# A change to a kernel

A Trainium2 kernel in Tile for eight cores. Each change is traced through the code before it is run; then its result is given, and at the end why.

## The inputs

From the reference program:

~~~python
D_MODEL = 1024
BATCH = 1
SEQ = 1024
DEPTH = 1
A_GROUPS = 4
A_GROUP_CH = 128
A_CHUNK = 128
A_WIDTH = A_GROUPS * A_GROUP_CH
B_HEADS = 4
B_HEAD_DIM = 128
B_CONV = 4
B_CHUNK = 64
B_WIDTH = B_HEADS * B_HEAD_DIM
C_PATTERNS = ((128, 1), (512, 4), (2048, 16))
C_GROUPS = 3
C_HEADS = 4
C_HEAD_DIM = 128
C_BLOCK = 128
C_WIDTH = C_HEADS * C_HEAD_DIM
C_QK_W = C_GROUPS * C_WIDTH
REL_BUCKETS = 32
REL_MAX_DIST = 2048
N_BRANCH = 3
BRANCH_W = 512
N_IN = 2 * A_WIDTH + 4 * B_WIDTH + 2 * B_HEADS + 2 * C_QK_W + C_WIDTH + N_BRANCH * D_MODEL
MOE_GROUPS = 4
MOE_EXPERTS_PER_GROUP = 8
MOE_EXPERTS = MOE_GROUPS * MOE_EXPERTS_PER_GROUP
MOE_TOPK = 2
MOE_FF = 512
MOE_BLOCK = 128
EPS = 1e-6
kernel_name = 'hybrid_gated_parallel_mixers_hier_moe'
~~~

The reference program's inputs, by name, type and shape, before any split over the cores:

~~~text
x: bfloat16 [1, 1024, 1024]
norm_mix_g: bfloat16 [1, 1024]
w_in: bfloat16 [1, 1024, 9736]
a_ln_g: bfloat16 [1, 512]
a_ln_b: bfloat16 [1, 512]
a_w_s: bfloat16 [1, 4, 128, 128]
a_b_s: bfloat16 [1, 4, 128]
b_conv_w: bfloat16 [1, 4, 1536]
b_a_log: bfloat16 [1, 4]
b_dt_bias: bfloat16 [1, 4]
b_norm_g: bfloat16 [1, 128]
rel_bias: bfloat16 [32, 12]
w_branch: bfloat16 [1, 3, 512, 1024]
w_out: bfloat16 [1, 1024, 1024]
norm_ffn_g: bfloat16 [1, 1024]
w_group: bfloat16 [1, 1024, 4]
w_expert: bfloat16 [1, 1024, 32]
w1: bfloat16 [1, 32, 1024, 512]
w3: bfloat16 [1, 32, 1024, 512]
w2: bfloat16 [1, 32, 512, 1024]
final_norm_g: bfloat16 [1024]
~~~

## The kernel

This version passes the check below. Parts that the changes do not touch are left out, as marked.

~~~python
import math
import ml_dtypes
import numpy as np
import concourse.bass as bass
from concourse import mybir
F = mybir.dt.float32
BF = mybir.dt.bfloat16
H = mybir.dt.float16
FR = mybir.dt.float32r
A = mybir.ActivationFunctionType
OP = mybir.AluOpType
AX = mybir.AxisListType
RG = [list(range(8))]
NEG = -30000.0
BIG = 1.0e30
def input_shard_spec():
    r8 = ("core_a", "core_b", "hbm")
    return {
        "w1": (None, r8, None, None),
        "w3": (None, r8, None, None),
        "w2": (None, r8, None, None),
    }
def _bucket(dist):
    n = np.maximum(dist, 0)
    large = 16 + (np.log(np.maximum(n, 1) / 16) / math.log(2048 / 16) * 16).astype(np.int32)
    large = np.minimum(large, 31)
    return np.where(n < 16, n, large).astype(np.int32)
def _bias_table():
    tab = np.zeros((2, 33, 4, 640), np.float32)
    delta = 511 - np.arange(640)
    for p in range(2):
        for a in range(4):
            if a == 0:
                d = 2 * delta
                ok = (d >= 0) & (d <= 128)
            elif a == 1:
                d = 2 * delta + 2 * p - 1
                ok = (d >= 0) & (d <= 128)
            elif a == 2:
                d = 2 * delta
                ok = (d >= 0) & (d % 4 == 0) & (d // 4 <= 128)
            else:
                d = 2 * delta
                ok = (d >= 0) & (d % 16 == 0) & (d // 16 <= 128)
            bk = _bucket(np.clip(d, 0, None))
            for b in range(32):
                tab[p, b, a] = (ok & (bk == b)).astype(np.float32)
            tab[p, 32, a] = np.where(ok, 0.0, NEG)
    return tab.reshape(2, 33, 4 * 640)
def _consts():
    i = np.arange(128)
    same = (i[:, None] // 64) == (i[None, :] // 64)
    ident = np.eye(128)
    uincl = same & (i[:, None] <= i[None, :])
    tri = i[:, None] < i[None, :]
    incl_t = uincl
    strict = same & (i[None, :] < i[:, None])
    strict_t = same & (i[:, None] < i[None, :])
    bd = (i[:, None] // 16) == (i[None, :] // 16)
    rows = [
        ident,
        tri,
        np.ones((128, 128)),
        np.tile(i[None, :] + 1, (128, 1)),
        uincl,
        same,
        np.where(incl_t, 0.0, -BIG),
        np.where(strict, 0.0, BIG),
        strict_t,
        bd,
        (i[:, None] <= i[None, :]),
    ]
    return np.stack([np.asarray(r, np.float32) for r in rows], 1)
NCON = 11
RB0 = 60 * 1024
RC0 = RB0 + 76 * 1024
NBYTES = {F: 4, BF: 2, H: 2, FR: 4, mybir.dt.int32: 4}
class Region:
    def __init__(self, pool, base):
        self.pool, self.top, self.tags = pool, base, {}
    def reserve(self, key, size, bufs=1):
        self.tags[key] = [self.top, size, bufs, 0]
        self.top += size * bufs
    def tile(self, shape, dt, name=None, tag=None, bufs=1, size=None):
        n = NBYTES[dt]
        for d in shape[1:]:
            n *= d
        key = tag or name
        if key not in self.tags:
            slot = (max(n, size or 0) + 63) // 64 * 64
            self.tags[key] = [self.top, slot, bufs, 0]
            self.top += slot * bufs
        ent = self.tags[key]
        base, slot, bufs, cnt = ent
        assert n <= slot, (name, n, slot)
        ent[3] += 1
        return self.pool.tile(shape, dt, name=name, tag="%s_%d" % (key, cnt), offset=base + cnt % bufs * slot)
NC0 = 4
(C_ID, C_TRI, C_ONE, C_IOTA) = range(4)
(C_U, C_SAME, C_MT, C_MP, C_ST, C_BD, C_LEQ) = range(7)
def kernel(tc, ins, outs):
    nc = tc.nc
    V, S, G, T, Y = nc.vector, nc.scalar, nc.gpsimd, nc.tensor, nc.sync
    x = ins["x"][0]
    w_in = ins["w_in"][0]
    out = outs[0][0]
    pid = Y.partition_id()
    hh = pid // 2
    pp = pid % 2
    vpid = V.partition_id()
    spid = S.partition_id()
    tpid = T.partition_id()
    con_d = nc.inline_tensor(_consts(), name="con_d")
    percore = np.zeros((8, 128, 4), np.float32)
    for r in range(8):
        percore[r, :, 0] = r & 1
        percore[r, :, 1] = 1 - (r & 1)
        percore[r, :64, 2] = 1.0
        percore[r, 64:, 3] = 1.0
    rcn = np.zeros((128, 8, 4, 3), np.float16)
    rcn[..., 0] = (np.arange(128)[:, None] + 128 * np.arange(8)[None, :])[:, :, None]
    rcn[..., 1] = 1
    rc_d = nc.inline_tensor(rcn, name="rc_d")
    c2n = np.zeros((128, 2), np.float32)
    c2n[:, 0] = 1024 + np.arange(128)
    c2n[:, 1] = -c2n[:, 0]
    c2_d = nc.inline_tensor(c2n, name="c2_d")
    per_d = nc.inline_tensor(percore, name="per_d")
    idb_d = nc.inline_tensor(np.eye(128, dtype=ml_dtypes.bfloat16), name="idb_d")
    bt_d = nc.inline_tensor(_bias_table().astype(ml_dtypes.bfloat16), name="bt_d")
    scr = nc.dram_tensor("bias_scr", [4, 128, 640], BF)
    def mm(o, l, r, start=True, stop=True, chk=False):
        return T.matmul(o, l, r, start=start, stop=stop, skip_group_check=chk)
    def rsqrt_col(dst, src, eps):
        G.tensor_scalar(dst, src, eps, None, OP.add)
        n = dst.shape[0]
        G.tensor_tensor(dst, dst, neghalf[:n, 0:1].to_broadcast(list(dst.shape)), OP.pow)
    from contextlib import ExitStack
    with ExitStack() as es:
        p0 = es.enter_context(tc.sbuf_pool(name="p0", bufs=1))
        ps = [es.enter_context(tc.psum_pool(name="ps", bufs=1))]
        def pj(shape=(128, 512), dt=F, name="pj"):
            return ps[0].tile(list(shape), dt, tag="pj", bufs=3, name=name)
        def sm(shape=(128, 512), dt=F, name="sm"):
            return ps[0].tile(list(shape), dt, tag="sm", bufs=3, name=name)
        def ga(shape=(128, 512), dt=F, name="ga"):
            return ps[0].tile(list(shape), dt, tag="ga", bufs=2, name=name)
        pm_ = es.enter_context(tc.sbuf_pool(name="pm", bufs=1))
        pA = Region(pm_, 0)
        hc = pA.tile([128, 8, 1024], H, tag="hc", name="hc")
        p1 = Region(pm_, RB0)
        pc = Region(pm_, RC0)
        for t_, z_, b_ in (
            ("s0", 2048, 1), ("s1", 2048, 1), ("s2", 2048, 1), ("s3", 2048, 1),
            ("NN", 1024, 1), ("Xn", 1024, 2), ("XTn", 1024, 2), ("rt", 2048, 2),
        ):
            p1.reserve(t_, z_, b_)
        xB = [p1.tile([128, 1024], BF, name="xB%d" % n, tag="s%d" % n) for n in range(4)]
        for n in range(4):
            Y.dma_start(out=xB[n][:], in_=x[bass.ds(pp * 512 + n * 128, 128), :])
        identb = p0.tile([128, 128], BF, name="identb")
        S.dma_start(out=identb[:], in_=idb_d[:])
        xh = p1.tile([16, 1024], BF, tag="sa2", name="xh")
        S.dma_start(out=xh[:], in_=x[bass.ds(spid % 2 * 496, 16), :])
        con = p0.tile([128, NC0, 128], F, name="con")
        Y.dma_start(out=con[:, 0, :], in_=con_d[:][:, 0, :])
        gm = p0.tile([128, 8], BF, name="gm")
        Y.dma_start(out=gm[:], in_=ins["norm_mix_g"][0].rearrange("(k p) -> p k", p=128))
        per = p0.tile([128, 4], F, name="per")
        Y.dma_start(out=per[:], in_=per_d[:][bass.ds(pid, 1)].rearrange("o a b -> (o a) b"))
        cnm = p1.tile([128, NCON - NC0, 128], F, name="cnm")
        wB = p1.tile([128, 4, 8, 128], BF, tag="wB", name="wB")
        wBv = w_in[:, 1024:3072].rearrange("(k p) (j h c) -> p j k h c", p=128, j=4, h=4)
        wba8 = p1.tile([128, 8, 8], BF, name="wba8")
        def load_wB(j):
            Y.dma_start(
                out=wB[:, j], in_=wBv[:, j, :, bass.ds(hh, 1), :].rearrange("p k o c -> p k (o c)")
            )
        load_wB(1)
        load_wB(0)
        Y.dma_start(out=wba8[:], in_=w_in[:, 3072:3080].rearrange("(k p) c -> p k c", p=128))
        cwb = p1.tile([128, 3, 4], BF, name="cwb")
        cwv = ins["b_conv_w"][0].rearrange("q (j h c) -> c j h q", j=3, h=4)
        def load_cw(j):
            Y.dma_start(out=cwb[:, j, :], in_=cwv[:, j, bass.ds(hh, 1), :].rearrange("c o q -> c (o q)"))
        load_cw(1)
        load_cw(0)
        load_wB(2)
        load_cw(2)
        Y.dma_start(out=cnm[:], in_=con_d[:][:, NC0:NCON, :])
        sc8 = p0.tile([128, 2, 4], BF, name="sc8")
        Y.dma_start(out=sc8[:, 0, :], in_=ins["b_a_log"][0:1, :].to_broadcast([128, 4]))
        Y.dma_start(out=sc8[:, 1, :], in_=ins["b_dt_bias"][0:1, :].to_broadcast([128, 4]))
        load_wB(3)
        Y.dma_start(out=con[:, 1:NC0, :], in_=con_d[:][:, 1:NC0, :])
        ngb = p0.tile([128, 1], BF, name="ngb")
        Y.dma_start(out=ngb[:], in_=ins["b_norm_g"][0].rearrange("(p o) -> p o", o=1))
        wvu = [pA.tile([128, 8, 512], BF, tag="wst", bufs=4, name="wvu%d" % q) for q in range(2)]
        wCa = pA.tile([128, 4, 8, 128], BF, tag="wst", bufs=4, name="wCa")
        wCb = pA.tile([128, 4, 8, 128], BF, tag="wst", bufs=4, name="wCb")
        wC = [wCa[:, j] for j in range(4)] + [wCb[:, j] for j in range(3)]
        wCq = w_in[:, 3080:6152].rearrange("(k p) (g h c) -> p g k h c", p=128, g=6, h=4)
        wCv = w_in[:, 6152:6664].rearrange("(k p) (h c) -> p k h c", p=128, h=4)
        for q, c0 in enumerate((512, 0)):
            lastw = Y.dma_start(out=wvu[q][:], in_=w_in[:, c0:c0 + 512].rearrange("(k p) c -> p k c", p=128))
        def load_wC():
          nonlocal lastw
          grd0 = p0.tile([1, 16], H, name="grd0")
          with tc.issue_after(lastw.ins):
            lastw = Y.dma_start(out=grd0[:], in_=ohn[0:1, 0, 0:16])
          with tc.issue_after(lastw.ins):
           for j in range(6):
            Y.dma_start(out=wC[j], in_=wCq[:, j, :, bass.ds(hh, 1), :].rearrange("p k o c -> p k (o c)"))
           Y.dma_start(out=wC[6], in_=wCv[:, :, bass.ds(hh, 1), :].rearrange("p k o c -> p k (o c)"))
        yd = [nc.dram_tensor("yd%d" % q, [1152, 512], BF) for q in range(2)]
        hd = nc.dram_tensor("h2_all", [1024, 1024], BF)
        rbb = pc.tile([32, 12], BF, name="rbb")
        Y.dma_start(out=rbb[:], in_=ins["rel_bias"][:, :])
        btab = pc.tile([33, 4, 640], BF, tag="lg", bufs=2, name="btab", size=5632)
        Y.dma_start(out=btab[:].rearrange("p a c -> p (a c)"), in_=bt_d[:][bass.ds(pp, 1)].rearrange("o a b -> (o a) b"))
        neghalf = p0.tile([128, 1], F, name="neghalf")
        V.memset(neghalf[:], -0.5)
        epst = p0.tile([128, 1], F, name="epst")
        V.memset(epst[:], 4e-6)
        ident = con[:, C_ID, :]
        gmf = p0.tile([128, 8], F, name="gmf")
        V.tensor_copy(gmf[:], gm[:])
        onesf = p0.tile([128, 128], F, name="onesf")
        G.memset(onesf[:], 1.0)
        onesr = p0.tile([128, 128], FR, name="onesr")
# ... lines 231 to 233 left out
        hi = p1.tile([128, 8, 528], BF, tag="hi", name="hi")
        lo = p1.tile([128, 8, 528], BF, tag="lo", name="lo")
        ss5 = p0.tile([128, 5], F, name="ss5")
        V.memset(ss5[:], 1.0)
        jnk = [p1.tile([128, 1024], BF, name="jnk%d" % q, tag="sq", bufs=2) for q in range(2)]
        pxt = [t(shape=(128, 2, 512), dt=BF, name="pxt") for t in (pj, pj, pj, sm)]
        def stat(n):
            if n % 2:
                V.tensor_tensor_reduce(
                    out=jnk[1][:], in0=xB[n][:], in1=xB[n][:], scale=1.0 / 1024, scalar=0.0,
                    op0=OP.mult, op1=OP.add, accum_out=ss5[:, n:n + 1],
                )
            else:
                S.activation(jnk[0][:], xB[n][:], A.Square, scale=1.0 / 32, accum_out=ss5[:, n:n + 1])
# ... lines 248 to 265 left out
        rs5 = p0.tile([128, 5], F, name="rs5")
        G.tensor_tensor(rs5[:], ss5[:], neghalf[:, 0:1].to_broadcast([128, 5]), OP.pow)
        ssh = p0.tile([16, 1], F, name="ssh")
# ... lines 269 to 272 left out
        rsb = p1.tile([128, 528], F, name="rsb")
# ... lines 274 to 277 left out
        ohi = pc.tile([128, 8, 128], BF, name="ohi")
        olo = pc.tile([128, 8, 128], BF, name="olo")
        ohn = pc.tile([128, 8, 128], H, name="ohn")
# ... lines 281 to 286 left out
        phs = p1.tile([128, 8, 16], F, tag="xh", name="phs")
# ... lines 288 to 290 left out
        rso = p0.tile([128, 2], F, name="rso")
        with tc.issue_after(anc.ins):
            V.tensor_copy(rso[:, 0:1], rs5[:, bass.ds(vh, 1)])
            V.tensor_scalar(rso[:, 1:2], rso[:, 0:1], 0.5, None, OP.mult)
        with tc.collective(replica_groups=RG, shared_outs=[hc[:]], sems=1) as cc:
            (rv,) = cc.sems
            inc = cc.remote_dma_broadcast_einops(
                hc[:], ohn[:].rearrange("p k f -> p (k f)"), remote_sem=rv, repeat="R p f -> S p R f"
            )
            cc.wait_inc(rv, inc, acquire=[hc[:]])
        load_wC()
        cw = p1.tile([128, 3, 4], F, name="cw")
        with tc.issue_after(anc.ins):
            V.tensor_copy(cw[:, 0:2], cwb[:, 0:2])
        wba = p1.tile([128, 8, 2], BF, name="wba")
# ... lines 306 to 310 left out
        ab = p0.tile([128, 2], F, name="ab")
# ... lines 312 to 314 left out
        silu2 = p1.tile([128, 3, 512], F, name="silu2")
        zs = p1.tile([128, 512], F, name="zs")
        def b_proj(js, ps_):
            prs_ = [ps_(name="pr") for j in js]
            for k in range(8):
                for j, pr in zip(js, prs_):
                    mm(pr[:], wB[:, j, k, :], hi[:, k, 16:528], k == 0, False)
                    mm(pr[:], wB[:, j, k, :], lo[:, k, 16:528], False, k == 7)
            return prs_
        def b_conv(j, pr):
            prh = sm((128, 16), name="prh")
# ... lines 326 to 328 left out
            raw = p1.tile([128, 528], F, tag="raw", bufs=2, name="raw")
# ... lines 330 to 335 left out
            acc = p1.tile([128, 512], F, tag="acc", bufs=2, name="acc")
# ... lines 337 to 341 left out
            th = p1.tile([128, 512], F, tag="th", bufs=2, name="th")
# ... lines 343 to 353 left out
        pbs = p1.tile([128, 4, 2], F, name="pbs")
        V.tensor_tensor(pbs[:], pba[:], rs5[:, 0:4].unsqueeze(2).to_broadcast([128, 4, 2]), OP.mult)
        sp = p1.tile([128, 4], F, name="sp")
        S.activation(sp[:], pbs[:, :, 1], A.Softplus, bias=ab[:, 1:2])
        ea = p1.tile([128, 1], F, name="ea")
        S.activation(ea[:], ab[:, 0:1], A.Exp)
        gg = p1.tile([128, 4], F, name="gg")
        V.tensor_scalar(gg[:], sp[:], ea[:], -1.0, OP.mult, OP.mult)
        be = p1.tile([128, 4], F, name="be")
# ... lines 363 to 367 left out
        for j in (1, 0):
            sq = p1.tile([128, 512], FR, tag="sq", bufs=2, name="sq")
# ... lines 370 to 372 left out
            rts[j] = p1.tile([128, 512], F, tag="rt", bufs=2, name="rt")
# ... lines 374 to 380 left out
        def blk(ap, n):
            return ap[:, n * 128:(n + 1) * 128]
        pgc = sm((128, 2, 4), name="pgc")
        mm(pgc[:, 0, :], cnm[:, C_U, :], gg[:])
        mm(pgc[:, 1, :], cnm[:, C_SAME, :], gg[:])
        gc = p1.tile([128, 4], F, name="gc")
        V.tensor_copy(gc[:], pgc[:, 0, :])
        ed = p1.tile([128, 4], F, name="ed")
        V.tensor_tensor(ed[:], pgc[:, 1, :], gc[:], OP.subtract)
        S.activation(ed[:], ed[:], A.Exp)
        egc = p1.tile([128, 4], F, name="egc")
# ... lines 392 to 395 left out
        DT = p1.tile([128, 512], F, tag="raw", bufs=2, name="DT")
        DN = p1.tile([128, 512], F, tag="raw", bufs=2, name="DN")
# ... lines 398 to 402 left out
        qd = p1.tile([128, 512], F, tag="sa2", name="qd")
# ... lines 404 to 408 left out
        egl = p1.tile([128, 8], F, name="egl")
# ... lines 410 to 413 left out
        bm = p1.tile([128, 512], F, tag="th", bufs=2, name="bm")
# ... lines 415 to 423 left out
        L = p1.tile([128, 512], F, tag="s0", name="L")
        for n in range(4):
            lastL = V.scalar_tensor_tensor(blk(L, n), blk(pkk, n), be[:, n:n + 1], blk(DN, n), OP.mult, OP.mult)
        LT = p1.tile([128, 512], F, tag="s1", name="LT")
# ... lines 428 to 432 left out
        at = p1.tile([128, 512], F, tag="th", bufs=2, name="at")
        V.scalar_tensor_tensor(at[:], pkq[:], 128.0 ** -0.5, DT[:], OP.mult, OP.mult)
        def v4(ap):
            return ap.rearrange("p (n c) -> p n c", n=4)
        bdb = cnm[:, C_BD:C_BD + 1, :].to_broadcast([128, 4, 128])
        id4 = con[:, C_ID:C_ID + 1, :].to_broadcast([128, 4, 128])
        X = p1.tile([128, 512], H, tag="s2", name="X")
        XT = p1.tile([128, 512], H, tag="s3", name="XT")
        V.tensor_tensor(v4(X[:]), v4(L[:]), bdb, OP.mult)
        V.tensor_tensor(v4(XT[:]), v4(LT[:]), bdb, OP.mult)
        NN = p1.tile([128, 512], H, name="NN")
        G.tensor_tensor(NN[:], L[:], X[:], OP.subtract)
        R = p1.tile([128, 512], H, tag="acc", bufs=2, name="R")
        V.tensor_tensor(v4(R[:]), id4, v4(XT[:]), OP.subtract)
        def sqmm(l, r, name):
            p = sm(name=name)
            for n in range(4):
                mm(blk(p, n), blk(l, n), blk(r, n))
            return p
        def h16(tag, name):
            return p1.tile([128, 512], H, tag=tag, bufs=2, name=name)
        Xp, XTp = X, XT
        for rnd in range(3):
            pa = sqmm(XTp, Xp, "pa")
            Xn = h16("Xn", "Xn")
            S.activation(Xn[:], pa[:], A.Copy)
            if rnd < 2:
                pb = sqmm(Xp, XTp, "pb")
# ... lines 461 to 463 left out
            Rn = p1.tile([128, 512], H, tag="acc", bufs=2, name="Rn")
            V.tensor_tensor(Rn[:], R[:], prr[:], OP.add)
            R = Rn
# ... lines 467 to 470 left out
        QT = h16("XTn", "QT")
        S.activation(QT[:], pq1[:], A.Copy)
        pq0 = sqmm(R, NN, "pq0")
        Q = h16("Xn", "Q")
# ... lines 475 to 478 left out
        ZT = h16("Xn", "ZT")
# ... lines 480 to 487 left out
        th = p1.tile([128, 512], F, tag="sq", bufs=2, name="thz")
# ... lines 489 to 492 left out
        ng = p1.tile([128, 1], F, name="ng")
# ... lines 494 to 501 left out
        big1 = p1.tile([128, 2, 4, 256], F, tag="hi", name="big1")
        big2 = p1.tile([128, 2, 4, 256], F, tag="lo", name="big2")
        big3 = p1.tile([128, 2, 8, 128], F, tag="wB", name="big3")
# ... lines 505 to 507 left out
        bh = p1.tile([128, 4], F, name="bh")
        V.tensor_scalar(bh[:], be[:], 0.5, None, OP.mult)
        bg = p1.tile([128, 4], F, name="bg")
# ... lines 511 to 516 left out
        def pairs(lhs, rhs_, out_):
            for half in range(2):
                py = sm((128, 2, 256), name="py")
                for q in range(2):
                    n = half * 2 + q
                    mm(py[:, q, :], blk(lhs, n), rhs_[:, n, :])
                out_(slice(half * 2, half * 2 + 2), py)
        rh16 = p1.tile([128, 4, 256], H, tag="rt", bufs=2, name="rh16")
        yy16 = p1.tile([128, 4, 256], H, tag="rt", bufs=2, name="yy16")
        V.tensor_copy(rh16[:, 0:2], rhs[:, 0:2])
        G.tensor_copy(rh16[:, 2:4], rhs[:, 2:4])
        def to16(hs, py):
            (S.activation(yy16[:, hs, :], py[:], A.Copy) if hs.start else V.tensor_copy(yy16[:, hs, :], py[:]))
        def first(hs, py):
            V.tensor_copy(ya_[:, hs, :], py[:])
            G.tensor_tensor(y0[:, hs, :], rhs[:, hs, :], ya_[:, hs, :], OP.subtract)
        def resid(hs, py):
            V.tensor_tensor(rh16[:, hs, :], y0[:, hs, :], py[:], OP.subtract)
        def correct(hs, py):
            V.tensor_tensor(ya_[:, hs, :], ya_[:, hs, :], py[:], OP.add)
# ... lines 537 to 553 left out
        st = p1.tile([128, 9, 128], F, tag="silu2", name="st")
        gp = p1.tile([128, 8, 128], F, tag="hi", name="gp")
        gq = p1.tile([128, 512], F, tag="raw", bufs=2, name="gq")
# ... lines 557 to 567 left out
        sall = big3[:, 1]
        with tc.collective(replica_groups=RG, shared_outs=[sall], sems=1) as cc:
            (rv,) = cc.sems
            inc = cc.remote_dma_broadcast_einops(sall, st[:, 8, :], remote_sem=rv, repeat="R p f -> S p R f")
            cc.wait_inc(rv, inc, acquire=[sall])
        pgq = sm(name="pgq")
        for c in range(1, 8):
# ... lines 575 to 585 left out
        osb = p1.tile([128, 512], F, tag="acc", bufs=2, name="osb")
        S.activation(osb[:], po[:], A.Copy)
        sq = p1.tile([128, 512], FR, tag="sq", bufs=2, name="sqo")
# ... lines 589 to 592 left out
        rt = p1.tile([128, 512], F, tag="raw", bufs=2, name="rto")
        eps6 = p0.tile([128, 1], F, name="eps6")
# ... lines 595 to 598 left out
        ysnd = p1.tile([128, 4, 2, 256], H, tag="wB", name="ysnd")
# ... lines 600 to 602 left out
        yrb = p0.tile([128, 8, 256], H, name="yrb")
        with tc.collective(replica_groups=RG, shared_outs=[yrb[:]], sems=1) as cc:
            (rv,) = cc.sems
            inc = cc.remote_dma_broadcast_einops(
                yrb[:], ysnd[:].rearrange("p h s f -> p (h s) f"), remote_sem=rv, rearrange="R p S f -> S p R f"
            )
            cc.wait_inc(rv, inc, acquire=[yrb[:]])
        lng = pc.tile([128, 2, 512], BF, name="lng")
        Y.dma_start(out=lng[:, 0, :], in_=ins["a_ln_g"][0:1, :].to_broadcast([128, 512]))
        Y.dma_start(out=lng[:, 1, :], in_=ins["a_ln_b"][0:1, :].to_broadcast([128, 512]))
        wsb = pc.tile([128, 4, 128], BF, name="wsb")
        Y.dma_start(out=wsb[:], in_=ins["a_w_s"][0].rearrange("g t s -> t g s"))
        bsb = pc.tile([128, 4], BF, name="bsb")
        Y.dma_start(out=bsb[:], in_=ins["a_b_s"][0].rearrange("g t -> t g"))
        def lo_pass(p, lhs, src, k0, last):
            for q in range(4):
                mm(p, lhs[:, k0 + q, :], src[:, q, :], False, last and q == 3)
        def own_proj(c0, name, w=None):
            p = ga(name=name)
            for k in range(8):
                mm(p[:], ohi[:, k, :], w[:, k, :], k == 0, False)
            for q in range(2):
                lo_pass(p[:], olo, w[:, 4 * q:4 * q + 4, :], 4 * q, q == 1)
            return p
        bsf = pc.tile([128, 4], F, name="bsf")
        with tc.issue_after(lastL.ins):
            V.tensor_copy(bsf[:], bsb[:])
        pvv = own_proj(512, "pvv", wvu[0])
        vv = pc.tile([128, 512], F, name="vv")
        S.activation(vv[:], pvv[:], A.Gelu_apprx_tanh, scale=rso[:, 0:1])
        puu = own_proj(0, "puu", wvu[1])
        uu = pc.tile([128, 512], F, name="uu")
        S.activation(uu[:], puu[:], A.Gelu_apprx_tanh, scale=rso[:, 0:1])
        bst = pc.tile([128, 6], F, name="bst")
        V.bn_stats(bst[:], vv[:])
        mv = pc.tile([128, 2], F, name="mv")
        V.bn_aggr(mv[:], bst[:])
        rsv = pc.tile([128, 1], F, name="rsv")
# ... lines 641 to 647 left out
        wsT = pc.tile([128, 4, 128], F, name="wsT")
# ... lines 649 to 658 left out
        yah = p0.tile([128, 4, 128], H, name="yah")
        yal = p0.tile([128, 4, 128], H, name="yal")
# ... lines 661 to 664 left out
        def toks(k, other, s0=0, s1=2, h0=0, h1=4):
            q_ = (1 - tq) if other else tq
            return hcv[:, s0:s1, h0:h1, k, :, bass.ds(q_, 1)].rearrange("p s h i o -> p s h (i o)")
        rbf = pc.tile([33, 3], BF, name="rbf")
        V.memset(rbf[:], 1.0)
# ... lines 670 to 673 left out
        brow = pc.tile([128, 4, 640], BF, tag="lg", bufs=2, name="brow")
# ... lines 675 to 679 left out
        S.dma_start(out=scr[:, :, :].rearrange("a p c -> p a c"), in_=brow[:])
        bias = pc.tile([128, 1408], BF, name="bias")
# ... lines 682 to 684 left out
        qTc = pc.tile([128, 3, 512], BF, name="qTc")
        kTc = pc.tile([128, 2048], BF, name="kTc")
# ... lines 687 to 697 left out
        vt = pc.tile([128, 8, 128], BF, name="vt")
        vT = pc.tile([128, 2, 512], BF, name="vT")
# ... lines 700 to 708 left out
        ycs = p0.tile([128, 8, 64], BF, name="ycs")
        def att_logits(b):
# ... lines 711 to 724 left out
            lg = pc.tile([128, 1408], F, tag="lg", bufs=2, name="lg")
            mx = pc.tile([128, 4], F, tag="mx", bufs=2, name="mx")
# ... lines 727 to 732 left out
            for si, (o0, wd, pin) in enumerate(secs):
# ... lines 734 to 736 left out
                )
            return m0, m1, w0, w1_, w2_, lg, mx, secs
        def att_soft(b, m0, m1, w0, w1_, w2_, lg, mx, secs):
            nm = pc.tile([128, 1], F, tag="nm", bufs=2, name="nm")
            V.tensor_reduce(nm[:], mx[:], AX.X, OP.max)
            V.tensor_scalar(nm[:], nm[:], -1.0, None, OP.mult)
            P = pc.tile([128, 1408], BF, tag="P", bufs=2, name="P")
            dn = pc.tile([128, 4], F, tag="dn", bufs=2, name="dn")
            for si, (o0, wd, pin) in enumerate(secs):
                S.activation(P[:, o0:o0 + wd], lg[:, o0:o0 + wd], A.Exp, bias=nm[:], accum_out=dn[:, si:si + 1])
            rd = pc.tile([128, 1], F, tag="rd", bufs=2, name="rd")
            V.tensor_reduce(rd[:], dn[:], AX.X, OP.add)
            V.reciprocal(rd[:], rd[:])
            Pn = pc.tile([128, 6, 128], BF, tag="Pn", bufs=2, name="Pn")
# ... lines 751 to 754 left out
            V.tensor_scalar(Pf[:, 512:512 + w0], P[:, 512 - w0:512], rd[:], None, OP.mult)
            return m0, Pn
        def att_out(b, m0, Pn):
            slots = [(m, m) for m in range(b + 1)] + [(4 + m - m0, 4 + m) for m in range(m0, b + 1)]
            ptp = pj((128, 6, 128), BF, name="ptp")
            PT = pc.tile([128, 6, 128], BF, tag="PT", bufs=2, name="PT")
# ... lines 761 to 778 left out
        ycr = p0.tile([128, 8, 64], BF, name="ycr")
        with tc.collective(replica_groups=RG, shared_outs=[ycr[:]], sems=1, stream="c") as cc:
            (rv,) = cc.sems
            inc = cc.remote_dma_broadcast_einops(ycr[:], ycs[:], remote_sem=rv, rearrange="R p S f -> S p R f")
            cc.wait_inc(rv, inc, acquire=[ycr[:]])
        gt = pA.tile([128, 3, 1024], F, tag="gt", name="gt")
        zt = p0.tile([128, 256], BF, name="zt")
# ... lines 786 to 797 left out
        ):
            t_[e_] = (hcx if e_ == 0 and nm_ != "w2" else pw).tile(
                [128, 4, 1024] if nm_ == "w2" else [128, 8, 512], BF, name="%ss%d" % (nm_, e_)
            )
        def ew(t, src):
            return Y.dma_start(out=t[:], in_=src.rearrange("(k p) c -> p k c", p=128))
        lastd = None
        def after(fn):
            nonlocal lastd
            if lastd is None:
                lastd = fn()
                return
            with tc.issue_after(lastd.ins):
                lastd = fn()
        def ld_e(t, nm, e):
            return lambda: ew(t[e], ins[nm][0, e])
        wgt = [None] * 6
        def ld_g(j):
            def f():
                wgt[j] = pA.tile([128, 8, 512], BF, tag="wst", bufs=4, name="wg%d" % j)
                return ew(wgt[j], w_in[:, 6664 + j * 512:7176 + j * 512])
            return f
        def ld_wbr(b):
            def f():
                wbrt[b] = pA.tile([128, 4, 1024], BF, tag="wst", bufs=4, name="wbr%d" % b)
                return ew(wbrt[b], ins["w_branch"][0, b])
            return f
        wbrt = [None, None, None]
        after(ld_g(0))
# ... lines 827 to 855 left out
        gfb = pl.tile([128, 1024], BF, name="gfb")
        gob = pl.tile([128, 1024], BF, name="gob")
        wr = pl.tile([128, 8, 36], BF, name="wr")
        xo = pl.tile([128, 1024], BF, name="xo")
        rc = pl.tile([128, 8, 4, 3], H, name="rc")
        c2 = p0.tile([128, 2], F, name="c2")
        Y.dma_start(out=c2[:], in_=c2_d[:])
        gfc = p0.tile([128, 8], BF, name="gfc")
        Y.dma_start(out=gfc[:], in_=ins["norm_ffn_g"][0].rearrange("(k p) -> p k", p=128))
        wos = [None, None]
        def ld_wos(b):
            def f():
                wos[b] = pA.tile([128, 4, 1024], BF, tag="wst", bufs=4, name="wos%d" % b)
                return ew(wos[b], ins["w_out"][0, b * 512:(b + 1) * 512])
            return f
        after(ld_wos(0))
        after(ld_wos(1))
# ... lines 873 to 881 left out
        yc = pl.tile([128, 4, 128], BF, tag="hd", bufs=4, name="yc")
# ... lines 883 to 891 left out
                mm(brc[:], yc[:, k, :], wbr[2][:, k, cs], k == 0, k == 3)
            V.scalar_tensor_tensor(gt[:, 2, cs], gt[:, 2, cs], 1.0, brc[:], OP.add, OP.mult)
            V.tensor_tensor(gt[:, 0, cs], gt[:, 0, cs], gt[:, 2, cs], OP.add)
        yb = pl.tile([128, 4, 256], H, tag="xT", bufs=2, name="yb")
        V.tensor_copy(
            yb[:],
            yrb[:].rearrange("p (h s) f -> p h s f", s=2)[:, :, bass.ds(vpid % 2, 1), :].rearrange("p h o f -> p h (o f)"),
        )
        mh = pl.tile([128, 8, 128], H, tag="xT", bufs=2, name="mh")
        ml = pl.tile([128, 8, 128], H, name="ml")
        for hf in range(2):
            cs = slice(hf * 512, (hf + 1) * 512)
            brb = ga(name="brb")
            for k in range(4):
                mm(brb[:], yb[:, k, 0:128], wbr[1][:, k, cs], k == 0, False)
            lo_pass(brb[:], yb[:, :, 128:256], wbr[1][:, :, cs], 0, True)
            V.scalar_tensor_tensor(gt[:, 1, cs], gt[:, 1, cs], 1.0, brb[:], OP.add, OP.mult)
            V.tensor_tensor(gt[:, 0, cs], gt[:, 0, cs], gt[:, 1, cs], OP.add)
            pm = sm((128, 4, 128), name="pm")
            for q in range(4):
                T.transpose(pm[:, q, :], gt[:, 0, (hf * 4 + q) * 128:(hf * 4 + q + 1) * 128], ident)
            ks = slice(hf * 4, hf * 4 + 4)
            S.activation(mh[:, ks, :], pm[:], A.Copy)
            V.tensor_tensor(ml[:, ks, :], pm[:], mh[:, ks, :], OP.subtract)
        x2 = pl.tile([128, 1024], F, name="x2")
        h2T = pl.tile([128, 8, 128], F, name="h2T")
        jk = pl.tile([128, 1024], BF, tag="th_", name="jk")
        xg = pl.tile([128, 1024], F, name="xg")
        ss2 = p0.tile([128, 2], F, name="ss2")
        for hf in range(2):
            cs = slice(hf * 512, (hf + 1) * 512)
            px = pj(name="px")
            for k in range(8):
                mm(px[:], mh[:, k, :], wos[k // 4][:, k % 4, cs], k == 0, False)
            for q in range(2):
                lo_pass(px[:], ml, wos[q][:, :, cs], 4 * q, q == 1)
            V.scalar_tensor_tensor(x2[:, cs], px[:], 0.5, xo[:, cs], OP.mult, OP.add)
            S.activation(jk[:, cs], x2[:, cs], A.Square, scale=1.0 / 32, accum_out=ss2[:, hf:hf + 1])
            pm = sm((128, 4, 128), name="pm2")
            for q in range(4):
                T.transpose(pm[:, q, :], x2[:, (hf * 4 + q) * 128:(hf * 4 + q + 1) * 128], ident)
            ks = slice(hf * 4, hf * 4 + 4)
            S.activation(h2T[:, ks, :], pm[:], A.Copy)
            G.tensor_tensor(xg[:, cs], x2[:, cs], gfb[:, cs], OP.mult)
        rs2 = p0.tile([128, 1], F, name="rs2")
        V.tensor_scalar(rs2[:], ss2[:, 0:1], ss2[:, 1:2], 1e-6, OP.add, OP.add)
        G.tensor_tensor(rs2[:], rs2[:], neghalf[:], OP.pow)
        h2b = pl.tile([128, 1024], BF, name="h2b")
        S.activation(h2b[:, 0:512], xg[:, 0:512], A.Copy, scale=rs2[:])
        V.tensor_scalar(h2b[:, 512:1024], xg[:, 512:1024], rs2[:], None, OP.mult)
        wrf = pl.tile([128, 8, 36], F, name="wrf")
        V.tensor_tensor(wrf[:], wr[:], gfc[:].unsqueeze(2).to_broadcast([128, 8, 36]), OP.mult)
        plg = sm((128, 36), name="plg")
        for k in range(8):
            mm(plg[:], h2T[:, k, :], wrf[:, k, :], k == 0, k == 7)
        gmx = p0.tile([128, 1], F, name="gmx")
        V.tensor_reduce(gmx[:], plg[:, 0:4], AX.X, OP.max)
        oh = p0.tile([128, 4], F, name="oh")
        V.tensor_scalar(oh[:], plg[:, 0:4], gmx[:], None, OP.is_equal)
        sel4 = p0.tile([128, 4, 8], F, name="sel4")
        V.tensor_tensor(
            sel4[:], plg[:, 4:36].rearrange("p (g e) -> p g e", g=4), oh[:].unsqueeze(2).to_broadcast([128, 4, 8]), OP.mult
        )
        sel = p0.tile([128, 8], F, name="sel")
        V.tensor_reduce(sel[:], sel4[:].rearrange("p g e -> p e g"), AX.X, OP.add)
        t8 = p0.tile([128, 8], F, name="t8")
        V.max(t8[:], sel[:])
        ngx = p0.tile([128, 2], F, name="ngx")
        V.tensor_scalar(ngx[:, 0:1], gmx[:], rs2[:], -1.0, OP.mult, OP.mult)
        V.tensor_scalar(ngx[:, 1:2], t8[:, 0:1], rs2[:], -1.0, OP.mult, OP.mult)
        eg = p0.tile([128, 4], F, name="eg")
        den = p0.tile([128, 1], F, name="den")
        S.activation(eg[:], plg[:, 0:4], A.Exp, scale=rs2[:], bias=ngx[:, 0:1], accum_out=den[:])
        e8 = p0.tile([128, 8], F, name="e8")
        S.activation(e8[:], sel[:], A.Exp, scale=rs2[:], bias=ngx[:, 1:2])
        g8 = p0.tile([128, 8], F, name="g8")
        V.scalar_tensor_tensor(g8[:], sel[:], t8[:, 1:2], e8[:], OP.is_ge, OP.mult)
        dd2 = p0.tile([128, 1], F, name="dd2")
        V.tensor_reduce(dd2[:], g8[:], AX.X, OP.add)
        V.tensor_tensor(dd2[:], dd2[:], den[:], OP.mult)
        V.reciprocal(dd2[:], dd2[:])
        gw = p0.tile([128, 4, 8], F, name="gw")
        V.scalar_tensor_tensor(
            gw[:], oh[:].unsqueeze(2).to_broadcast([128, 4, 8]), dd2[:], g8[:].unsqueeze(1).to_broadcast([128, 4, 8]),
            OP.mult, OP.mult,
        )
        gall = pl.tile([128, 8, 32], F, tag="hd", bufs=4, name="gall")
        hdv = hd[:, :].rearrange("(r p) f -> p r f", p=128)
        with tc.collective(replica_groups=RG, shared_outs=[hd[:, :], gall[:]], sems=3) as cc:
            i0 = cc.remote_dma_broadcast_einops(
                hdv[:, :, 0:512], h2b[:, 0:512], remote_sem=cc.sems[0], repeat="R p f -> S p R f"
            )
            i1 = cc.remote_dma_broadcast_einops(
                gall[:], gw[:].rearrange("p g e -> p (g e)"), remote_sem=cc.sems[1], repeat="R p f -> S p R f"
            )
            i2 = cc.remote_dma_broadcast_einops(
                hdv[:, :, 512:1024], h2b[:, 512:1024], remote_sem=cc.sems[2], repeat="R p f -> S p R f"
            )
            cc.wait_inc(cc.sems[1], i1, acquire=[gall[:]])
            cc.wait_inc(cc.sems[0], i0, acquire=[hd[:, :]])
            cc.wait_inc(cc.sems[2], i2, acquire=[hd[:, :]])
        tri16 = p0.tile([128, 2, 128], BF, name="tri16")
        with tc.issue_after(lastL.ins):
            V.tensor_copy(tri16[:], con[:, C_TRI:C_TRI + 2, :])
        itx = pl.tile([128, 128, 8], H, name="itx")
        G.tensor_copy(itx[:], con[:, C_IOTA, :].unsqueeze(2).to_broadcast([128, 128, 8]))
        gmy = gall[:, :, bass.ds(vpid * 4, 4)]
        msk = p0.tile([128, 4, 8], BF, name="msk")
        V.tensor_scalar(msk[:], gmy.rearrange("p j e -> p e j"), 0.0, None, OP.is_gt)
        pcu = ga((128, 4, 8), name="pcu")
        mm(pcu[:], tri16[:, 0, :], msk[:], True, False)
        for d in range(1, 8):
            mm(pcu[:, :, d:8], tri16[:, 1, :], msk[:, :, 0:8 - d], False, d == 7)
        pos = p0.tile([128, 4, 8], H, name="pos")
        V.scalar_tensor_tensor(pos[:], pcu[:], 1.0, msk[:], OP.add, OP.mult)
        V.tensor_copy(rc[:, :, :, 2], gmy)
        pct = ga((128, 4), name="pct")
        for j in range(8):
            mm(pct[:], tri16[:, 1, :], msk[:, :, j], j == 0, j == 7)
        mxc = p0.tile([128, 1], F, name="mxc")
        mxi = p0.tile([128, 1], mybir.dt.int32, name="mxi")
        Sm = pA.tile([128, 4, 128, 8], H, tag="wst", bufs=4, name="Sm")
        def gather(e, q=None):
            V.tensor_tensor(Sm[:, e], itx[:], pos[:, e:e + 1, :].to_broadcast([128, 128, 8]), OP.is_equal)
            psl = sm((128, 3), name="psl")
            for j in range(8):
                mm(psl[:], Sm[:, e, :, j], rc[:, j, e, :], j == 0, j == 7)
            gii = p0.tile([128, 2], mybir.dt.int32, tag="gii", bufs=4, name="gii")
            V.tensor_copy(gii[:, 0:1], psl[:, 0:1])
            dum = p0.tile([128, 1], F, tag="dum", bufs=4, name="dum")
            V.tensor_scalar(dum[:], psl[:, 0:1], c2[:, 0:1], None, OP.add)
            V.scalar_tensor_tensor(gii[:, 1:2], psl[:, 1:2], c2[:, 1:2], dum[:], OP.mult, OP.add)
            slg = p0.tile([128, 1], F, tag="slg", bufs=4, name="slg")
            V.tensor_copy(slg[:], psl[:, 2:3])
            xe = pl.tile([128, 1024], BF, tag="xe", bufs=4, name="xe")
            G.indirect_dma_start(xe[:], None, hd[:, :], bass.IndirectOffsetOnAxis(ap=gii[:, 0:1], axis=0))
            return xe, gii, slg
        def hidden(e, xe):
            pst = sm((128, 8, 128), BF, name="pst")
            for k in range(8):
                T.transpose(pst[:, k, :], xe[:, k * 128:(k + 1) * 128], identb[:])
            xt_ = pl.tile([128, 8, 128], BF, tag="xT", bufs=2, name="xT")
            V.tensor_copy(xt_[:, 0:4], pst[:, 0:4])
            S.activation(xt_[:, 4:8], pst[:, 4:8], A.Copy)
            ph1, ph3 = pj((128, 4, 128), name="ph1"), pj((128, 4, 128), name="ph3")
            for ph_, w in ((ph1, w1s[e]), (ph3, w3s[e])):
                for f in range(4):
                    fs = slice(f * 128, (f + 1) * 128)
                    for k in range(8):
                        mm(ph_[:, f, :], w[:, k, fs], xt_[:, k, :], k == 0, k == 7)
            th_ = pl.tile([128, 4, 128], F, tag="th_", name="th_")
            S.activation(th_[:], ph1[:], A.Tanh, scale=0.5)
            V.scalar_tensor_tensor(th_[:], th_[:], 1.0, ph1[:], OP.add, OP.mult)
            hd_ = pl.tile([128, 4, 128], BF, tag="hd", bufs=4, name="hd")
            V.scalar_tensor_tensor(hd_[:], th_[:], 0.5, ph3[:], OP.mult, OP.mult)
            return hd_
        def outp(e, hd_, gii, slg, q):
            py_ = ga(name="py_")
            for f in range(4):
                mm(py_[:], hd_[:, f, :], w2s[e][:, f, q * 512:(q + 1) * 512], f == 0, f == 3)
            ye = pl.tile([128, 512], BF, tag="ye", bufs=4, name="ye")
            S.activation(ye[:], py_[:], A.Copy, scale=slg[:])
            G.indirect_dma_start(
                yd[q][:, :], bass.IndirectOffsetOnAxis(ap=gii[:, 1:2], axis=0), ye[:], None, compute_op=OP.add
            )
        gs_ = [gather(e) for e in range(4)]
        grd = p0.tile([1, 16], BF, name="grd")
        after(lambda: Y.dma_start(out=grd[:], in_=gs_[3][0][0:1, 0:16]))
        for nm, t, e in (("w3", w3s, 2), ("w2", w2s, 2), ("w1", w1s, 3), ("w3", w3s, 3), ("w2", w2s, 3)):
            after(ld_e(t, nm, e))
        V.tensor_reduce(mxc[:], pct[:], AX.X, OP.max)
        V.tensor_copy(mxi[:], mxc[:])
        cnt = nc.values_load(mxi[0:1, 0:1], min_val=0, max_val=1024)
        hds = []
        for e in range(4):
            hds.append(hidden(e, gs_[e][0]))
            for q in range(2):
                outp(e, hds[e], gs_[e][1], gs_[e][2], q)
        def more(rd_):
            with tc.If(cnt > 128 * rd_):
                V.tensor_scalar(pos[:], pos[:], -128.0, None, OP.add)
                for e in range(4):
                    xe, gii, slg = gather(e)
                    h_ = hidden(e, xe)
                    for q in range(2):
                        outp(e, h_, gii, slg, q)
                if rd_ < 7:
                    more(rd_ + 1)
        more(1)
        yin = [pA.tile([128, 8, 512], BF, tag="wst", bufs=4, name="yin%d" % q) for q in range(2)]
        with tc.collective(replica_groups=RG, shared_outs=[yin[0][:], yin[1][:]], sems=2) as cc:
            incs = [
                cc.remote_dma_broadcast_einops(
                    yin[q][:], yd[q][0:1024, :].rearrange("(s p) f -> p s f", p=128), remote_sem=cc.sems[q],
                    rearrange="R p S f -> S p R f",
                )
                for q in range(2)
            ]
            for q in range(2):
                cc.wait_inc(cc.sems[q], incs[q], acquire=[yin[q][:]])
        ssf = p0.tile([128, 2], F, name="ssf")
        of = [pl.tile([128, 512], BF, tag="ye", bufs=4, name="of%d" % q) for q in range(2)]
        for hf in range(2):
            cs = slice(hf * 512, (hf + 1) * 512)
            pf = pj(name="pf")
            for r in range(8):
                mm(pf[:], identb[:], yin[hf][:, r, :], r == 0, r == 7)
            V.tensor_tensor(x2[:, cs], x2[:, cs], pf[:], OP.add)
            S.activation(of[hf][:], x2[:, cs], A.Square, scale=1.0 / 32, accum_out=ssf[:, hf:hf + 1])
        rsf = p0.tile([128, 1], F, name="rsf")
        V.tensor_scalar(rsf[:], ssf[:, 0:1], ssf[:, 1:2], 1e-6, OP.add, OP.add)
        G.tensor_tensor(rsf[:], rsf[:], neghalf[:], OP.pow)
        oall = [pA.tile([128, 8, 512], BF, name="oall%d" % q, tag="wst", bufs=4) for q in range(2)]
        for q in range(2):
            cs = slice(q * 512, (q + 1) * 512)
            V.scalar_tensor_tensor(of[q][:], x2[:, cs], rsf[:], gob[:, cs], OP.mult, OP.mult)
        with tc.collective(replica_groups=RG, shared_outs=[oall[0][:], oall[1][:]], sems=2) as cc:
            incs = [
                cc.remote_dma_broadcast_einops(oall[q][:], of[q][:], remote_sem=cc.sems[q], repeat="R p f -> S p R f")
                for q in range(2)
            ]
            for q in range(2):
                cc.wait_inc(cc.sems[q], incs[q], acquire=[oall[q][:]])
        for q in range(2):
            for s_ in range(2):
                Y.dma_start(
                    out=out[s_ * 512:(s_ + 1) * 512, q * 512:(q + 1) * 512].rearrange("(h p) d -> p h d", p=128),
                    in_=oall[q][:].rearrange("p (h s) d -> p s h d", s=2)[:, s_],
                )
~~~

## The check

Each version is built for the chip and then run in the instruction-level simulator with its race detector on. The run must end, and the outputs must be finite and agree with the reference within bounds. A version can fail by a data race, a semaphore race, a deadlock, NaN or inf, wrong values, a read of memory that it has not written, or a refusal by the build. The simulator fills memory that was never written with NaN and refuses most reads of bytes that still belong to an earlier tile. Tile gives a tile its slot at its first write; tiles of one tag take their slots in the order in which the code first writes them, while other ready work may be reordered; a deadlock over slots is found when the kernel is built. The race detector takes semaphore waits and drains, with what follows from them, as order. Queue order serves between TensorE's matmuls and transposes, except in the row-tile case below; on another engine it does not order a compute instruction's write after an earlier compute instruction's read, whatever the distance. It also counts as data races, when nothing orders them, two engines on one PSUM bank and 32-partition quadrant, reads included; two matmuls from different row tiles of one tiling mode into one bank and quadrant; and two Pool instructions in which different Q7 cores both read or both write the same 16 partitions, the cores being counted from each operand's start partition. A wait on an engine's compute instruction covers its earlier compute instructions. Most reads of SBUF or PSUM bytes last written under another tensor's name are refused, padding included.

## Change 1, to the kernel above

~~~diff
--- before.py
+++ after.py
@@ -3,6 +3,8 @@
 import numpy as np
 import concourse.bass as bass
 from concourse import mybir
+from concourse.libnrt import PhysicalAddress
+from concourse.replica_groups import get_dma_mask_from_physical, logical_to_physical_core_id
 F = mybir.dt.float32
 BF = mybir.dt.bfloat16
 H = mybir.dt.float16
@@ -20,6 +22,15 @@
         "w3": (None, r8, None, None),
         "w2": (None, r8, None, None),
     }
+def _route_to_rank0(arm):
+    rank = arm.logical % 8
+    dst = logical_to_physical_core_id(arm.logical - rank, arm.node_id_4)
+    pa = PhysicalAddress.from_phys(dst, node_id=arm.node_id_4)
+    mask = get_dma_mask_from_physical(arm.pa.phys, dst)
+    while bin(mask).count("1") > 8:
+        mask &= mask - 1
+    assert bin(mask).count("1") == 8 and pa.rid == arm.pa.rid
+    return rank, {"pid": pa.pnc, "routing_id": pa.rid, "dma_engine_mask": mask}
 def _bucket(dist):
     n = np.maximum(dist, 0)
     large = 16 + (np.log(np.maximum(n, 1) / 16) / math.log(2048 / 16) * 16).astype(np.int32)
@@ -1089,6 +1100,9 @@
             ]
             for q in range(2):
                 cc.wait_inc(cc.sems[q], incs[q], acquire=[yin[q][:]])
+        oall = [pA.tile([128, 8, 512], BF, name="oall%d" % q, tag="wst", bufs=4) for q in range(2)]
+        for q in range(2):
+            V.memset(oall[q][:], 0.0)
         ssf = p0.tile([128, 2], F, name="ssf")
         of = [pl.tile([128, 512], BF, tag="ye", bufs=4, name="of%d" % q) for q in range(2)]
         for hf in range(2):
@@ -1101,17 +1115,17 @@
         rsf = p0.tile([128, 1], F, name="rsf")
         V.tensor_scalar(rsf[:], ssf[:, 0:1], ssf[:, 1:2], 1e-6, OP.add, OP.add)
         G.tensor_tensor(rsf[:], rsf[:], neghalf[:], OP.pow)
-        oall = [pA.tile([128, 8, 512], BF, name="oall%d" % q, tag="wst", bufs=4) for q in range(2)]
         for q in range(2):
             cs = slice(q * 512, (q + 1) * 512)
             V.scalar_tensor_tensor(of[q][:], x2[:, cs], rsf[:], gob[:, cs], OP.mult, OP.mult)
         with tc.collective(replica_groups=RG, shared_outs=[oall[0][:], oall[1][:]], sems=2) as cc:
-            incs = [
-                cc.remote_dma_broadcast_einops(oall[q][:], of[q][:], remote_sem=cc.sems[q], repeat="R p f -> S p R f")
-                for q in range(2)
-            ]
-            for q in range(2):
-                cc.wait_inc(cc.sems[q], incs[q], acquire=[oall[q][:]])
+            for arm in tc.SwitchCoreId([mybir.EngineType.Pool], n=128):
+                rank, to = _route_to_rank0(arm)
+                for q in range(2):
+                    cc.remote_dma(oall[q][:, rank, :], of[q][:], remote_sem=cc.sems[q], **to)
+                if rank == 0:
+                    for q in range(2):
+                        cc.wait_inc(cc.sems[q], 64, acquire=[oall[q][:]])
         for q in range(2):
             for s_ in range(2):
                 Y.dma_start(
~~~

### Trace

1. Hunks in the diff's order.
 - Imports: address helpers.
 - `_route_to_rank0(arm)`: computes a rank, a destination physical core, a routing id and an 8-bit engine mask. No memory is touched.
 - `oall` allocation moves up, after the `yin` collective. Two `V.memset(oall[q][:], 0.0)` are added, on tag `wst`, shape [128, 8, 512] bf16.
 - The old allocation line goes.
 - The last collective: two broadcasts and two unconditional waits per core go. In their place comes a switch on Pool with 128 arms, two `cc.remote_dma` per arm, and two `wait_inc(..., 64)` in arms with rank 0 only. The closing `Y.dma_start` of `oall` to `out` is unchanged and still runs on every core.

2. Slots of `wst`. Does moving the allocation alter a slot? `Region.tile` uses `cnt % bufs * slot`, with `cnt` advanced per call. The order of calls at the end is `Sm`, `yin0`, `yin1`, `oall0`, `oall1`, both before and after, since no `wst` call lies between the old place and the new one. With `Sm` as count n, `oall0` is n+3, which is the slot of n-1 (`wos1` if it was last before `Sm`), and `oall1` is n+4, the slot of `Sm`. Size is 8 × 512 × 2 = 8192 bytes, equal to `Sm`'s 4 × 128 × 8 × 2. No space is added.

3. Are the earlier owners finished when the memset writes? `wos` is last read by the `px` matmuls. `Sm` is last read by the `psl` matmuls, in the four `gather` calls and inside `more(1)`. The memset is written after all of these in the code, and Tile derives the write-after-read waits from tile accesses. The memset does not read `yin`, so it may run early, but it cannot run before the `If` blocks end, because those touch `Sm`. `oall0` lies elsewhere, and its predecessor's readers precede the router. No cycle forms: neither predecessor depends on `oall`.

4. Operand rules. `V.memset` of bf16 in SBUF at a 64-byte slot is legal on VectorE. `of[q][:]` is [128, 512] bf16 and `oall[q][:, rank, :]` is [128, 512] bf16, so the shapes agree. `rank` is a Python integer per arm, from `arm.logical % 8`, in 0..7, so the index stays within the 8 blocks.

5. Routing by hand. Arm logical 0: rank 0, destination logical 0, itself. Arm 3: rank 3, destination logical 0. Arm 13: rank 5, destination logical 8. Arm 127: rank 7, destination logical 120. Groups of eight logical cores each have their own root; the assertion asks for one routing id within a group and exactly 8 engines. The loop clears the lowest set bit until 8 remain; a mask with fewer than 8 would trip the assertion at trace time. The values come from helpers that are not printed, so nothing more can be settled about them.

6. Semaphore count. Is 64 the right wait? Each of the eight ranks, the root included, sends one transfer per q to `cc.sems[q]` on the root. The Trainium skill's DMA page says that participating engines each post a strongly ordered +1 after their data. With 8 engines per transfer, a transfer contributes 8, and eight senders give 8 × 8 = 64. An intermediate value would not show which bytes landed, but 64 is the full sum, reached only when every engine of every sender has posted. Each q has its own semaphore. If the helper instead posted 16 per transfer, 64 would be met early, but the explicit reduction to exactly 8 engines fits the constant.

7. Does a remote write land in the root's `oall` before its memset? The collective names both tiles in `shared_outs`. In the previous form the same declaration was what told peers that a destination was free after `Sm` and `wos`. The memset is now one more local access before the collective, on the same tiles, and Tile tracks it as an earlier writer. The peers' ready signal therefore stands after the memset if it covers earlier accesses of `shared_outs`. The unprinted internals of the collective carry that; the printed lines show no bypass.

8. Does the root read before the data arrive? Its final `Y.dma_start` reads `oall[q]`, and `cc.wait_inc(cc.sems[q], 64, acquire=[oall[q][:]])` sits in the rank 0 arm. The read follows the Pool block that holds this wait. On the root all eight blocks [:, 0..7, :] are written by remote transfers, so the zeros are fully replaced.

9. Do the other seven cores hang? Their arms contain two sends and no wait, and their semaphores receive nothing, since all transfers aim at the group root. Removing the wait there matches removing the increments. `of` is produced by `V.scalar_tensor_tensor` before the collective, and it is a send source only.

10. What do the other seven write to `out`? Core with rank 5: `oall[0]` and `oall[1]` are set to 0.0 by the memset. No sender targets this core, because `dst` is `arm.logical - rank`. Then the four closing transfers run: for q = 0, s_ = 0 they write rows 0..511, columns 0..511 of `out` from zeros, and likewise the remaining three quarters. So `out` on ranks 1 to 7 is 1024 × 1024 zeros. These bytes were written under the `oall` name, so no unwritten read and no NaN arises. They are finite.

11. Does the check look at those outputs? Before the change, every core received all eight blocks and wrote the complete result, so all eight outputs agreed with the reference. `input_shard_spec` shards three inputs, and no printed line declares that the output comes only from rank 0. The check asks that "the outputs" agree with the reference. If every core's output is compared, seven of eight hold zeros against a normalised vector scaled by `gob`, far outside any bound. If only the root's is taken, its values are as before. No printed line selects one core.

12. Remaining places. The memsets neighbour `V.tensor_tensor(x2...)` on VectorE and touch other bytes. The Pool switch follows the `rsf` power on Pool; the sends wait for `of` from VectorE. Nothing reuses the last collective's semaphores.

13. Weighing. The riskiest new access is the remote write over the memset bytes, which `shared_outs` appears to order. Count, shapes and slots hold. The only fault followed to an end is that seven cores deliver zeros; it is met on every schedule when their outputs are compared. The forecast is finite but wrong values, with a sizeable chance of a pass should only rank 0's output be read.

Verdict before the run: it gives wrong values (chance of passing: 40 in 100).

### Result

The version passed the check.

## Why change 1 passed

A near version read memory that it had not written, or went out of bounds:

~~~text
concourse.bass_interp.WorkerFailure: Worker process crashed during simulation: 2 (exit code 1), 3 (exit code 1), 4 (exit code 1), 5 (exit code 1), 6 (exit code 1), 7 (exit code 1), 8 (exit code 1)
Worker 2 raised RuntimeError: Attempt to read data for sbuf tensor oall0_5744 (id: 527) accessed memory that's potentially conflicting with
- wos1_1497 (line 108, id: 199)
(The other workers' errors are in this exception's `raised`, and on stderr.)
~~~

From that version to this one:

~~~diff
--- before.py
+++ after.py
@@ -1101,4 +1101,7 @@
             for q in range(2):
                 cc.wait_inc(cc.sems[q], incs[q], acquire=[yin[q][:]])
+        oall = [pA.tile([128, 8, 512], BF, name="oall%d" % q, tag="wst", bufs=4) for q in range(2)]
+        for q in range(2):
+            V.memset(oall[q][:], 0.0)
         ssf = p0.tile([128, 2], F, name="ssf")
         of = [pl.tile([128, 512], BF, tag="ye", bufs=4, name="of%d" % q) for q in range(2)]
@@ -1113,5 +1116,4 @@
         V.tensor_scalar(rsf[:], ssf[:, 0:1], ssf[:, 1:2], 1e-6, OP.add, OP.add)
         G.tensor_tensor(rsf[:], rsf[:], neghalf[:], OP.pow)
-        oall = [pA.tile([128, 8, 512], BF, name="oall%d" % q, tag="wst", bufs=4) for q in range(2)]
         for q in range(2):
             cs = slice(q * 512, (q + 1) * 512)
~~~

The easiest place to break is the closing `Y.dma_start`, which reads `oall[q][:]` on every core, although `cc.remote_dma` sends blocks only to the rank 0 core of the group. On the other seven cores the only writer under the name `oall` is `V.memset(oall[q][:], 0.0)`.

The near version lacked that line. Its `oall0` still held bytes of `wos1`, four `wst` calls earlier, and seven workers, 2 to 8, crashed. Worker 2's message names the pair. The rule, that most reads of bytes last written under another tensor's name are refused, is the checker's.

The count also holds: eight senders, eight engines each, give the 64 in `cc.wait_inc(cc.sems[q], 64, acquire=[oall[q][:]])`. The call only declares the gain, and the later read of `oall` waits for it. On the other ranks the join pads the count to 64, so their closing reads do not wait for ever.

Those ranks then write zeros to `out`. As the run passed, likely only rank 0's output is compared; no printed line says so.

On a chip. No chip run of this version is shown, and a pass in the simulator leaves that open.

The trace in hindsight. Step 13 went wrong: its forecast rested on "met on every schedule when their outputs are compared" and so assumed that comparison. Step 11 had left both cases open and found that no printed line selects a core. The pointers were in the diff: `_route_to_rank0`, a wait only under `if rank == 0`, and zeros that every core sets and only the root has replaced. They show that the result is meant to be complete on one core, though not which output the check takes.

Step 10 did close the unwritten read correctly.

Step 8 placed the wait in the Pool block; `cc.wait_inc` holds no engine, and it is the later read of `oall` that waits. Step 9 took the absence of a wait on seven cores as settled and missed that their reads after the join wait for 64 too, met by padding.

To carry over. When a broadcast to all cores becomes a send to one, check on the other cores who writes the receive buffer under its own name before any read that still runs there, and what meets the count that read waits for. Do not assume that every core's output is compared.
